# A change to a kernel

A Trainium2 kernel in raw Bass. Each change is traced through the code before it is run; then its result is given, and at the end why.

## The inputs

From the reference program:

~~~python
D_MODEL = 1024
BATCH = 1
SEQ = 256
DEPTH = 2
CHUNK = 64
N_LEFT_CHUNKS = 8
BAND = (N_LEFT_CHUNKS + 1) * CHUNK
HEAD_DIM = 64
N_HEADS_A = 8
N_HEADS_B = 8
A_W = N_HEADS_A * HEAD_DIM
B_W = N_HEADS_B * HEAD_DIM
MIX_W = A_W + B_W
REL_CLIP = 256
Q_BLOCK = 128
LRU_WIDTH = D_MODEL
LRU_BLOCKS = 4
LRU_BLOCK_W = LRU_WIDTH // LRU_BLOCKS
CONV_WIDTH = 4
LRU_C = 8.0
D_FF = -(-(8 * D_MODEL) // (3 * 256)) * 256
RMS_EPS = 1e-6
N_ATTN_LAYERS = (DEPTH + 1) // 2
N_REC_LAYERS = DEPTH // 2
N_ATTN_HEADS = D_MODEL // HEAD_DIM
N_DIFF_HEADS = N_ATTN_HEADS // 4
DIL_GROUPS = ((128, 1), (512, 4), (2048, 16))
HEADS_PER_DIL = (N_ATTN_HEADS - N_DIFF_HEADS) // len(DIL_GROUPS)
N_DIL_HEADS = HEADS_PER_DIL * len(DIL_GROUPS)
DIL_WIDTH = N_DIL_HEADS * HEAD_DIM
DIFF_QK_DIM = HEAD_DIM // 2
DIFF_QK_WIDTH = N_DIFF_HEADS * 2 * DIFF_QK_DIM
DIFF_V_WIDTH = N_DIFF_HEADS * HEAD_DIM
ATTN_IN_WIDTH = 3 * DIL_WIDTH + 2 * DIFF_QK_WIDTH + DIFF_V_WIDTH
BLOCK = 128
HGRN_HEADS = 8
def setup_inputs(seed=0):
    out = dict(first_inputs(seed))
    for name, value in second_inputs(seed + 1).items():
        if name != "x":
            out[name + "_2"] = value
    return out
def setup_inputs(seed=0):
    import zlib
    import numpy as np
    out = dict(_drawn_inputs(seed))
    spreads = {}
    factors = {'rg_b_a': 8.0,
     'rg_b_i': 8.0,
     'attn_norm_2': 7.052,
     'dil_q_gain_2': 8.0,
     'dil_k_gain_2': 8.0,
     'diff_q_gain_2': 4.808,
     'diff_k_gain_2': 5.316,
     'diff_lambda_q2_2': 5.207,
     'diff_lambda_k2_2': 3.546,
     'diff_out_gain_2': 5.576,
     'ffn_norm_2': 3.454,
     'hgrn_norm_2': 4.36,
     'hgrn_lb_logits_2': 3.228,
     'hgrn_out_gain_2': 3.561,
     'moe_norm_2': 3.072}
    for name, (base, spread) in spreads.items():
        noise = np.random.default_rng([zlib.crc32(name.encode()), seed]).standard_normal(out[name].shape)
        drawn = base * np.exp(spread * noise) if base else spread * noise
        out[name] = __import__('jax').numpy.asarray(drawn.astype(out[name].dtype))
    for name, factor in factors.items():
        out[name] = (out[name] * factor).astype(out[name].dtype)
    return out
~~~

## The kernel

This version passes the check below. Parts that the changes do not touch are left out, as marked.

~~~python
from contextlib import ExitStack
import concourse.bass as bass
from concourse import mybir
P = 128
D = 1024
SEQ = 256
KT = D // P
TT = SEQ // P
HD = 64
KEYS = P + SEQ
N_HEADS_A = 8
N_HEADS_B = 8
# ... lines 13 to 42 left out
def build(nc, a, out):
    ctx = ExitStack()
    with ctx:
# ... lines 46 to 53 left out
        arena = sb("arena", [P, 8, 2048])
# ... lines 55 to 58 left out
        def page(i, n=1):
            if i >= 8:
                flat = ring[:, NS_EARLY:NS, :].rearrange("p s n -> p (s n)")
                return flat[:, (i - 8) * 2048:(i - 8 + n) * 2048]
            return arena[:, i:i + n, :].rearrange("p s n -> p (s n)")
        def page_r(i):
            return arena_r[i][:, :] if i < 8 else ring_r[NS_EARLY + (i - 8) // 2][i % 2][:, :]
        X = page(0).rearrange("p (t d) -> p t d", t=TT)
        XN = page(2).rearrange("p (t d) -> p t d", t=TT)
        HT = page(1).rearrange("p (k t) -> p k t", k=KT)
        HTf = page(1).rearrange("p (t k n) -> p t k n", t=TT, k=KT)
        HTl = page_r(1).rearrange("p (t k n) -> p t k n", t=TT, k=KT)
        HTh = page_r(2).rearrange("p (t k n) -> p t k n", t=TT, k=KT)
        unread = page(5).rearrange("p (t d) -> p t d", t=TT)
# ... lines 73 to 80 left out
        before = sb("before", [P, P])
# ... lines 82 to 96 left out
        wrouter = sb("wrouter", [P, KT, NE])
# ... lines 98 to 156 left out
        s_rstd = sem("s_rstd")
        s_xn = sem("s_xn")
        s_tr = sem("s_tr")
        s_hth = sem("s_hth")
        s_htl = sem("s_htl")
        w_hi = sem("w_hi")
        w_lo = sem("w_lo")
        w_used = sem("w_used")
        s_evac = sem("s_evac")
        s_y = sem("s_y")
        s_yss = sem("s_yss")
# ... lines 168 to 178 stand in the diff
                count += n
        s_g = sem("s_g")
        s_u = sem("s_u")
        s_sg = sem("s_sg")
        s_ft = sem("s_ft")
        s_v = sem("s_v")
        s_hh = sem("s_hh")
        s_h = sem("s_h")
        weights = []
        split_no = []
        def unit(shape, src, halves):
# ... lines 190 to 192 left out
        def columns_of(w, c0, halves):
            return unit(lambda v: v.rearrange("p (k n) -> p k n", k=KT),
# ... lines 195 to 224 left out
                        down[c - 1, h] = rows_pair(wd, 2 * c - 2 + h, True)
            gate[last, 0] = columns_of(wg, 512 * last, True)
            down[last - 2, 1] = rows_pair(wd, 2 * last - 3, True)
            up[last, 0] = columns_of(wu, 512 * last, True)
            for h in range(2):
                down[last - 1, h] = rows_pair(wd, 2 * last - 2 + h, True)
            down[last, 0] = rows_pair(wd, 2 * last, True)
            return gate, up, down
        A_w_in = a["attn_w_in"][0]
        R_w_in = a["rg_w_in"][0]
        E_w_in = a["attn_w_in_2"][0]
# ... lines 236 to 242 stand in the diff
        R_gate_w = [unit(lambda v: v.rearrange("p (k n) -> p k n", k=KT), a[n][0].rearrange("n (k p) j -> p (n k) j", p=P), True)
                    for n in ("rg_w_a", "rg_w_i")]
        R_plan += project(R_w_in, several("F", 256, 3), (0, 1, 2))
        R_out = project_out(a["rg_w_out"][0], raw=3)
        FFN.append(plan_ffn(a["ffn_w_gate"][1], a["ffn_w_up"][1], a["ffn_w_down"][1]))
        E_plan = project(E_w_in, several("F", 2304, 2) + several("H", 2816, 1) + several("F", 0, 6) + several("H", 1536, 3))
        E_out = project_out(a["attn_w_out_2"][0], (3, 0, 1, 2))
        FFN.append(plan_ffn(a["ffn_w_gate_2"][0], a["ffn_w_up_2"][0], a["ffn_w_down_2"][0]))
        G_plan = project(G_w_in, several("F", 1024, 4) + several("F", 0, 4) + several("H", 2048, 4) + several("F", 3072, 4))
        G_out = project_out(a["hgrn_w_out_2"][0], raw=2)
        N1 = len(weights)
# ... lines 254 to 263 left out
        def highs_to(act, last):
            while high_done[0] <= min(last, N1 - 1):
                u = high_done[0]
                high_done[0] += 1
                if split_no[u] is not None:
                    act.wait_ge(landed[u % NS_EARLY], landed_at(u))
                    nc.scalar.activation(slot_hi(u), slot_raw(u), ACT.Copy).then_inc(w_hi, 1)
        def lows_to(dve, last):
            while low_done[0] <= min(last, N1 - 1):
                u = low_done[0]
                low_done[0] += 1
                if split_no[u] is not None:
                    dve.wait_ge(w_hi, split_no[u] + 1)
                    nc.vector.tensor_tensor(slot_lo(u), slot_raw(u), slot_hi(u), ALU.subtract).then_inc(w_lo, 1)
# ... lines 278 to 282 left out
        used = lambda u: (w_used, u + 1)
# ... lines 284 to 289 left out
        y_done = lambda m, t: used(last_of[m]) if t else (s_y, m + 1)
# ... lines 291 to 306 left out
        def norm_high(act, k, t):
            if k % 2 == 0:
                act.wait_ge(s_tr, 4 * k + 2 * t + 1)
                nc.scalar.activation(half_of(HTf, t, 0), ps[:, 4 + 2 * t, :], ACT.Copy).then_inc(s_hth, 2)
                return
            for h in range(2):
                act.wait_ge(s_tr, 4 * k + 2 * t + h + 1)
                nc.scalar.activation(HTh[:, t, 4 * h:4 * h + 4, :].rearrange("p k n -> p (k n)"), ps[:, 4 + 2 * t + h, :],
                                     ACT.Copy).then_inc(s_hth, 1)
# ... lines 316 to 359 left out
        def norm_low(dve, k, t):
            if k % 2 == 0:
                dve.wait_ge(s_tr, 4 * k + 2 * t + 2)
                nc.vector.tensor_copy(half_of(HTf, t, 1), ps[:, 5 + 2 * t, :]).then_inc(s_htl, 2)
                return
            for h in range(2):
                dve.wait_ge(s_hth, 4 * k + 2 * t + h + 1)
                nc.vector.tensor_tensor(HTl[:, t, 4 * h:4 * h + 4, :].rearrange("p k n -> p (k n)"), ps[:, 4 + 2 * t + h, :],
                                        HTh[:, t, 4 * h:4 * h + 4, :].rearrange("p k n -> p (k n)"), ALU.subtract).then_inc(s_htl, 1)
# ... lines 369 to 392 left out
        def ffn_norm_scalar(act, k, first):
# ... lines 394 to 396 left out
            if has_post(k):
                highs_to(act, first + 1)
            norm_high(act, k, 0)
            highs_to(act, first + 2)
            if has_post(k):
                post_sums(act, k, 1)
                highs_to(act, first + 3)
                norm_sums(act, k, 1)
            else:
                norm_sums(act, k, 1)
                highs_to(act, first + 3)
            norm_high(act, k, 1)
        def ffn_norm_vector(dve, k, first):
# ... lines 410 to 413 left out
            if has_post(k):
                lows_to(dve, first + 1)
            norm_low(dve, k, 0)
            lows_to(dve, first + 1)
            if has_post(k):
                lows_to(dve, first + 2)
                post_gain(dve, k, 1)
                residual(dve, k, 1)
                lows_to(dve, first + 3)
                normalise_tokens(dve, k, 1)
            else:
                residual(dve, k, 1)
                lows_to(dve, first + 2)
                normalise_tokens(dve, k, 1)
                lows_to(dve, first + 3)
            norm_low(dve, k, 1)
        def by_columns(pe, u, bank, fs=(0, 1), ts=(0, 1), second=None):
            ts = slice(ts[0], ts[-1] + 1)
            w = slot_raw(u).rearrange("p (k n) -> p k n", k=KT)
            for f in fs:
                o = bank[:, f * SEQ:(f + 1) * SEQ].rearrange("p (t n) -> p t n", t=TT)[:, ts, :]
                for kt in range(KT):
                    if second and f == fs[0] and kt == KT // 2:
                        pe.wait_ge(*second)
                    mm = nc.tensor.matmul(o, w[:, kt, f * P:f * P + P], HTf[:, ts, kt, :], start=(kt == 0), stop=(kt == KT - 1))
            return mm
        def by_columns_split(pe, u, bank, xh, xl, fs=(0, 1)):
            wh, wl = (v.rearrange("p (k n) -> p k n", k=KT) for v in (slot_hi(u), slot_lo(u)))
            for f in fs:
                o, cs = bank[:, f * SEQ:(f + 1) * SEQ].rearrange("p (t n) -> p t n", t=TT), slice(f * P, f * P + P)
                for kt in range(KT):
                    nc.tensor.matmul(o, wh[:, kt, cs], xh[:, :, kt, :], start=(kt == 0), stop=False)
                    nc.tensor.matmul(o, wh[:, kt, cs], xl[:, :, kt, :], start=False, stop=False)
                    mm = nc.tensor.matmul(o, wl[:, kt, cs], xh[:, :, kt, :], start=False, stop=(kt == KT - 1))
            return mm
        def by_tokens_split(pe, u, bank, xh, xl, ts=(0, 1)):
            wh, wl = (v.rearrange("p (k n) -> p k n", k=KT) for v in (slot_hi(u), slot_lo(u)))
            for t in ts:
                o = bank[:, t * 256:(t + 1) * 256]
                for kt in range(KT):
                    nc.tensor.matmul(o, xh[:, t, kt, :], wh[:, kt, :], start=(kt == 0), stop=False)
                    nc.tensor.matmul(o, xh[:, t, kt, :], wl[:, kt, :], start=False, stop=False)
                    mm = nc.tensor.matmul(o, xl[:, t, kt, :], wh[:, kt, :], start=False, stop=(kt == KT - 1))
            return mm
        def by_tokens(pe, u, bank, ts=(0, 1), second=None):
            w = slot_raw(u).rearrange("p (k n) -> p k n", k=KT)
            for t in ts:
                for kt in range(KT):
                    if second and t == ts[0] and kt == KT // 2:
                        pe.wait_ge(*second)
                    mm = nc.tensor.matmul(bank[:, t * 256:(t + 1) * 256], HTf[:, t, kt, :], w[:, kt, :],
                                          start=(kt == 0), stop=(kt == KT - 1))
            return mm
        def first_tokens(pe, k, pairs):
            for t in range(TT):
                for n, (u, bank, how) in enumerate(pairs):
# ... lines 470 to 473 left out
                    if n == 0:
                        pe.wait_ge(s_hth, 4 * k + 2 * t + 2)
                    mm = how(pe, u, bank, ts=(t,), second=None if n else (s_htl, 4 * k + 2 * t + 2))
                    if t:
                        mm.then_inc(w_used, 1)
        first_units = lambda plan, n: [(plan[j][1], ps[:, j, :], by_tokens if plan[j][0] == "H" else by_columns) for j in range(n)]
        def unit_tensor(pe, plan, j, banks, part=None, x_split=None):
            kind, u, e = plan[j]
            if part != 1:
                weights_ready(pe, u)
                earlier = [plan[i][2] for i in range(j) if banks[i] == banks[j] and plan[i][2] is not None]
                if earlier:
                    pe.wait_ge(s_evac, earlier[-1] + 1)
            parts_ = (0, 1) if part is None else (part,)
            bank = ps[:, banks[j], :]
            if split_no[u] is not None:
                mm = (by_tokens_split if kind == "H" else by_columns_split)(pe, u, bank, *x_split, parts_)
            else:
                mm = by_tokens(pe, u, bank, ts=parts_) if kind == "H" else by_columns(pe, u, bank, fs=parts_)
            if part != 0:
                mm.then_inc(w_used, 1)
        def unit_scalar(act, plan, j, banks, dst, func=ACT.Copy, scale=1.0):
            act.wait_ge(*used(plan[j][1]))
            src = ps[:, banks[j], :]
            if plan[j][0] == "H":
# ... lines 499 to 526 left out
        hidden = [page_r(i).rearrange("p (r t n) -> p r t n", r=2, t=TT) for i in (3, 7)]
        silu = page(4)[:, 0:1024].rearrange("p (t n) -> p t n", t=TT)
        whole = page(4)[:, 1024:2048].rearrange("p (t n) -> p t n", t=TT)
# ... lines 530 to 532 left out
        gate_done = lambda n, c, t: used(FFN[n][0][c, halves_ff(c) - 1]) if t else (s_g, CHUNKS_FF * n + c + 1)
        up_done = lambda n, c, t: used(FFN[n][1][c, halves_ff(c) - 1]) if t else (s_u, CHUNKS_FF * n + c + 1)
        def ffn_tensor(pe, n):
            gate, up, down = FFN[n]
            last = CHUNKS_FF - 1
            def tokens(u, bank, c, h, t):
                weights_ready(pe, u)
                w, rows_ = width_ff(c), KT // halves_ff(c)
                wh, wl = (v.rearrange("p (k n) -> p k n", k=rows_) for v in (slot_hi(u), slot_lo(u)))
                o = ps[:, bank + t, 0:w]
                for kt in range(rows_):
                    k = rows_ * h + kt
                    nc.tensor.matmul(o, HTh[:, t, k, :], wh[:, kt, :], start=(k == 0), stop=False)
                    nc.tensor.matmul(o, HTl[:, t, k, :], wh[:, kt, :], start=False, stop=False)
                    mm = nc.tensor.matmul(o, HTh[:, t, k, :], wl[:, kt, :], start=False, stop=(k == KT - 1))
                return mm
            def gate_tokens(c, h, t):
                if c and h == 0 and t == 0:
                    pe.wait_ge(s_sg, count_ff(n, c - 1, 1))
                mm = tokens(gate[c, h], 0, c, h, t)
# ... lines 553 to 556 left out
            def up_tokens(c, h, t):
                if c and h == 0:
                    pe.wait_ge(s_h, count_ff(n, c - 1, t))
                mm = tokens(up[c, h], 2, c, h, t)
# ... lines 561 to 588 left out
            pe.wait_ge(s_htl, 4 * k + 1)
            gate_tokens(0, 0, 0)
            pe.wait_ge(s_htl, 4 * k + 2)
# ... lines 592 to 599 left out
            pe.wait_ge(s_htl, 4 * k + 3)
            gate_tokens(0, 0, 1)
            pe.wait_ge(s_htl, 4 * k + 4)
# ... lines 603 to 634 left out
        def ffn_scalar(act, n):
# ... lines 636 to 642 left out
            def high(c, t):
                act.wait_ge(s_ft, count_ff(n, c, t))
                if c >= 2:
                    act.wait_ge(*used(down[c - 2, 1]))
                w = width_ff(c)
                bank = ps[:, (0 if c == CHUNKS_FF - 1 else 2) + t, 0:w]
                nc.scalar.activation(hidden[0][:, c % 2, t, 0:w], bank, ACT.Copy).then_inc(s_hh, 1)
            for c in range(CHUNKS_FF):
                highs_to(act, gate[c, 0] + AHEAD_FF)
                if c:
                    high(c - 1, 0), high(c - 1, 1)
                if (c, 1) in gate:
                    highs_to(act, gate[c, 1] + AHEAD_FF)
                gated(c, 0), gated(c, 1)
                for h in range(halves_ff(c)):
                    highs_to(act, up[c, h] + AHEAD_FF)
                if c:
                    for h in range(2):
                        if (c - 1, h) in down:
                            highs_to(act, min(down[c - 1, h] + AHEAD_FF, down[CHUNKS_FF - 1, 0]))
            high(CHUNKS_FF - 1, 0), high(CHUNKS_FF - 1, 1)
        def ffn_vector(dve, n):
# ... lines 665 to 672 left out
            def low(c, t):
# ... lines 674 to 676 left out
                nc.vector.tensor_tensor(hidden[1][:, c % 2, t, 0:w], bank, hidden[0][:, c % 2, t, 0:w], ALU.subtract)\
                    .then_inc(s_h, 1)
            for c in range(CHUNKS_FF):
                lows_to(dve, gate[c, 0] + AHEAD_FF)
                if c:
                    low(c - 1, 0), low(c - 1, 1)
                if (c, 1) in gate:
                    lows_to(dve, gate[c, 1] + AHEAD_FF)
                for h in range(halves_ff(c)):
                    lows_to(dve, up[c, h] + AHEAD_FF)
                product(c, 0), product(c, 1)
                if c:
                    for h in range(2):
                        if (c - 1, h) in down:
                            lows_to(dve, min(down[c - 1, h] + AHEAD_FF, down[CHUNKS_FF - 1, 0]))
# ... lines 692 to 760 left out
        def params_first(dve, step):
            nc.vector.tensor_scalar(z24[:, 0:8], column("lambda", 0, 8), -1.0, None, ALU.mult)
            nc.vector.tensor_tensor(z24[:, 8:16], column("lb", 0, 8), column("lb", 8, 8), ALU.subtract)
            nc.vector.tensor_tensor(z24[:, 16:24], column("lb", 8, 8), column("lb", 0, 8), ALU.subtract)
# ... lines 765 to 772 left out
        def params_last(dve, step):
# ... lines 774 to 779 left out
            nc.vector.tensor_tensor(ln_dif, sp24[:, 8:16], sp24[:, 16:24], ALU.subtract)
            step.link(nc.vector.tensor_tensor(neg_lam, elam[:, 1:2], elam[:, 0:1], ALU.subtract))
            nc.vector.tensor_scalar(neg_lam, neg_lam, -LAM_INIT, None, ALU.add).then_inc(params_ok, 1)
        def setup_exp(act):
            act.wait_ge(params_ok, 1)
            nc.scalar.activation(e24, e24, ACT.Exp).then_inc(exp_par, 1)
            nc.scalar.activation(elam, lam2, ACT.Exp).then_inc(exp_par, 1)
        def setup_ln(act):
            act.wait_ge(exp_par, 2)
            nc.scalar.activation(e24, e24, ACT.Ln, bias=1.0).then_inc(exp_par, 1)
        QK = page(3, 2).rearrange("p (f t) -> p f t", t=SEQ)
        V = page(5).rearrange("p (t d) -> p t d", t=TT)
# ... lines 792 to 798 stand in the diff
        a_s, a_sc, a_mx, a_e, a_pn = (sem("a_" + n) for n in ("s", "sc", "mx", "e", "pn"))
        a_na, a_ln, a_sp, a_cum, a_d, a_w = (sem("a_" + n) for n in ("na", "ln", "sp", "cum", "d", "w"))
        a_t, a_pt, a_pv, a_ot = (sem("a_" + n) for n in ("t", "pt", "pv", "ot"))
        A_banks = (0, 1, 2, 3) + (0, 1) * 4
        A_head = lambda n: n + 8 if n < 8 else n - 8
        A_turn_bank = lambda n: 6 + n % 2 if n < 8 else n % 2
        def A_tensor(pe):
            pe.wait_ge(ident_ok, 1)
# ... lines 807 to 813 stand in the diff
                if m:
                    pe.wait_ge(a_sc, 2 * m)
                for c, keys in ((slice(0, P), slice(0, P)), (slice(P, KEYS), slice(0, SEQ))):
                    for n in pair_:
                        g = A_head(n)
                        fq = g // 2 if g < 8 else 8 + (g - 8) // 2
                        r = slice(HD * (n % 2), HD * (n % 2) + HD)
                        q = slice(0, P) if c.start == 0 else slice(P, SEQ)
                        mm = nc.tensor.matmul(ps[:, 4 + n % 2, c], QK[r, fq, q], QK[r, fq + 4, keys], start=True, stop=True)
                        if c.start:
                            mm.then_inc(a_s, 1)
            def turn(m):
                for n in (2 * m, 2 * m + 1):
# ... lines 827 to 834 left out
                    for c in range(3):
                        mm = nc.tensor.transpose(ps[:, A_turn_bank(n), c * P:(c + 1) * P],
                                                 A_sc[n // 4][:, n % 4, c * P:(c + 1) * P], ident[:, :])
                    mm.then_inc(a_t, 1)
            def values(m):
                pe.wait_ge(a_pt, 2 * m + 2)
                if m >= 6:
                    pe.wait_ge(s_ol, split_at["A out"] + m - 6)
# ... lines 843 to 849 left out
                        o = ps[HD * (n % 2):HD * (n % 2) + HD, 2 + m % 2, :]
                        mm = nc.tensor.matmul(o[:, t * P:SEQ], V[:, t, g * HD:(g + 1) * HD],
                                              A_pt[:, n % 2, t * SEQ:SEQ + t * P], start=(t == 0), stop=(t == 1))
                        if t:
                            mm.then_inc(a_pv, 1)
            def out(n, t):
                if t == 0:
                    pe.wait_ge(*((a_ot, 2 * n + 2) if n < 2 else (s_ol, split_at["A out"] + 2 * n - 3)))
                    pe.wait_ge(a_sc, 16)
                else:
                    pe.wait_ge(a_pt, 8)
                out_tensor(pe, A_out, 0, OT, n, t, A_split)
# ... lines 862 to 867 stand in the diff
            for m in range(4):
                half(8 + m, 0)
                if m:
                    values(m - 1)
                turn(m)
                half(8 + m, 1)
                scores(4 + m)
            values(3)
            out(0, 0)
            turn(4)
            out(1, 0)
            values(4)
            turn(5)
            out(0, 1)
            values(5)
            turn(6)
            out(1, 1)
            values(6)
            turn(7)
            out(2, 0)
            values(7)
            out(3, 0)
            out_tensor(pe, A_out, 0, OT, 2, 1, A_split)
            out_tensor(pe, A_out, 0, OT, 3, 1, A_split)
# ... lines 892 to 897 stand in the diff
            act.dma_start(wrouter[:, :, :], a["moe_w_router_2"][0].rearrange("(k p) e -> p k e", p=P)).then_inc(small_in, 16)
            def evac(j):
                if A_plan[j][0] == "H":
                    c0 = 512 + 256 * (j - 4) if j < 6 else 256 * (j - 10)
                    unit_scalar(act, A_plan, j, A_banks, V[:, :, c0:c0 + 256])
                else:
                    f = (8, 12, 10, 14, 0, 0, 0, 4, 2, 6)[j]
                    unit_scalar(act, A_plan, j, A_banks, QK[:, f:f + 2, :], scale=HD ** -0.5 if f in (8, 10, 0, 2) else 1.0)
            def softplus(b):
                act.wait_ge(a_na, b + 1)
                step.link(nc.scalar.activation(A_na, A_na, ACT.Exp))
# ... lines 909 to 913 left out
            def weights(b):
                act.wait_ge(a_d, b + 1)
                nc.scalar.activation(A_sc[b], A_sc[b], ACT.Exp).then_inc(a_w, 1)
            def exps(b):
                act.wait_ge(a_mx, b - 1)
                c0 = 4 * (b - 2)
                for i in range(4):
                    for t, c in enumerate((slice(0, P), slice(P, KEYS))):
                        ins = nc.scalar.activation(A_sc[b][:, i, c], A_sc[b][:, i, c], ACT.Exp,
                                                   bias=neg_max[:, t, c0 + i:c0 + i + 1],
                                                   accum_out=sums[:, t, c0 + i:c0 + i + 1])
                ins.then_inc(a_e, 1)
            def turned(n):
                act.wait_ge(a_t, n + 1)
                if n >= 2:
                    act.wait_ge(a_pv, n - 1)
                nc.scalar.activation(A_pt[:, n % 2, :], ps[:, A_turn_bank(n), 0:KEYS], ACT.Copy).then_inc(a_pt, 1)
            def output(q):
                act.wait_ge(a_pv, 2 * q + 2)
                if q < 4:
                    nc.scalar.activation(OT[:, q + 4, :], ps[:, 2 + q % 2, 0:SEQ], ACT.Copy).then_inc(a_ot, 1)
# ... lines 935 to 947 stand in the diff
            evac(9)
            output(1), turned(4), turned(5)
            evac(10)
            exps(2)
            output(2), turned(6), turned(7)
            evac(11)
            output(3)
            exps(3)
            for m in range(4, 8):
                if m > 4:
                    output(m - 1)
                turned(2 * m), turned(2 * m + 1)
                if m in (4, 5, 6):
                    highs_to(act, A_out[2][0] + m - 4)
            highs_to(act, A_out[2][0] + 3)
# ... lines 963 to 970 stand in the diff
                    nc.vector.tensor_tensor(A_sc[n // 4][:, n % 4, :], ps[:, 4 + n % 2, 0:KEYS], stickmask[:, :],
                                            ALU.add).then_inc(a_sc, 1)
            def biased(*ns):
                for n in ns:
                    g = A_head(n)
                    sc = A_sc[n // 4]
                    dve.wait_ge(a_s, n + 1)
                    nc.vector.tensor_tensor(sc[:, n % 4, 0:P], ps[:, 4 + n % 2, 0:P], A_bias[:, g, P:SEQ][:, ::-1], ALU.add)
                    nc.vector.tensor_tensor(sc[:, n % 4, P:KEYS], ps[:, 4 + n % 2, P:KEYS], A_bias[:, g, P:KEYS][:, ::-1],
                                            ALU.add).then_inc(a_sc, 1)
            def minus_abs(b):
# ... lines 982 to 984 left out
                nc.vector.scalar_tensor_tensor(A_na, A_sc[b], -1.0, A_sc[b], ALU.mult, ALU.min).then_inc(a_na, 1)
            def softplus(b):
                dve.wait_ge(a_ln, b + 1)
                nc.vector.scalar_tensor_tensor(A_na, A_sc[b], 0.0, A_na, ALU.max, ALU.add).then_inc(a_sp, 1)
# ... lines 989 to 995 left out
            def log_weights(b):
                dve.wait_ge(a_cum, b + 1)
                nc.vector.tensor_tensor(A_sc[b], A_sc[b], A_na, ALU.subtract).then_inc(a_d, 1)
            def maxima(b):
                dve.wait_ge(a_sc, 4 * b + 4)
                c = slice(4 * (b - 2), 4 * (b - 2) + 4)
                nc.vector.tensor_reduce(neg_max[:, 0, c], A_sc[b][:, :, 0:P], AX.X, ALU.max, negate=True)
                nc.vector.tensor_reduce(neg_max[:, 1, c], A_sc[b][:, :, P:KEYS], AX.X, ALU.max, negate=True).then_inc(a_mx, 1)
            def normalised(b):
                c0 = 4 * (b - 2)
                dve.wait_ge(a_e, b - 1)
                r = sums[:, :, c0:c0 + 4]
                step.link(nc.vector.reciprocal(r, r))
                for i in range(4):
                    for t, c in enumerate((slice(0, P), slice(P, KEYS))):
                        w = A_sc[b][:, i, c]
# ... lines 1012 to 1027 stand in the diff
            biased(8)
# ... lines 1029 to 1038 stand in the diff
            maxima(3)
            params_last(dve, step)
            normalised(3)
            def output_low(q):
                dve.wait_ge(s_oh, split_at["A out"] + q - 4)
                nc.vector.tensor_tensor(A_split[1][:, q - 4, :], ps[:, 2 + q % 2, 0:SEQ], A_split[0][:, q - 4, :],
                                        ALU.subtract).then_inc(s_ol, 1)
            lows_to(dve, A_out[2][0])
            output_low(4)
            lows_to(dve, A_out[3][0])
            output_low(5)
            lows_to(dve, A_out[3][0] + 1)
            output_low(6)
            output_low(7)
            lows_to(dve, A_out[3][0] + 2)
# ... lines 1054 to 1064 left out
        tiles = lambda i: page(i).rearrange("p (f t) -> p f t", f=KT)
# ... lines 1066 to 1068 left out
        R_split = [page_r(9)[:, 1024 * v:1024 * v + 1024].rearrange("p (f t) -> p f t", t=SEQ) for v in range(2)]
        R_tokens = (HTh, page_r(9).rearrange("p (t k n) -> p t k n", t=TT, k=KT))
        R_conv = [page_r(i).rearrange("p (f t) -> p f t", f=KT) for i in (3, 4)]
        r_x, r_xc, r_gates, r_sig, r_ix, r_tau, r_exp, r_mult, r_one, r_u, r_h, r_y = (
            sem("r_" + n) for n in ("x", "xc", "gates", "sig", "ix", "tau", "exp", "mult", "one", "u", "h", "y"))
        def R_tensor(pe):
            first_tokens(pe, 2, first_units(R_plan, 3))
            w = [[v(u).rearrange("p (k n) -> p k n", k=KT) for v in (slot_hi, slot_lo)] for u in R_gate_w]
            def gates(u):
                pe.wait_ge(s_ol, split_at["R conv"] + u)
                for j in (2 * u, 2 * u + 1):
# ... lines 1080 to 1082 left out
                    for i in range(2):
# ... lines 1084 to 1091 left out
                        if j == KT - 1:
                            mm.then_inc(w_used, 1)
                    if j < KT - 1:
                        mm.then_inc(r_gates, 1)
            def project_split(j):
                unit_tensor(pe, R_plan, j, R_banks, x_split=R_tokens)
            pe.wait_ge(s_ol, split_at["R tokens"])
# ... lines 1099 to 1108 left out
            pe.wait_ge(r_sig, KT)
            for n in range(4):
                pe.wait_ge(r_y, n + 1)
                if n == 3:
                    pe.wait_ge(s_ol, split_at["R out"])
                out_tensor(pe, R_out, 1, R_y, n, 0, R_split)
            out_last_tokens(pe, R_out, 1, R_y, R_split)
        gates_done = lambda j: (r_gates, j + 1) if j < KT - 1 else used(R_gate_w[1])
        def R_scalar(act, step):
            norm_scalar(act, 2)
            def last_tap(j):
                act.wait_ge(*used(R_plan[j][1]))
                for f in range(2):
                    ins = nc.scalar.activation(R_xc[:, 2 * j + f, :], ps[:, j, f * SEQ:(f + 1) * SEQ], ACT.Identity,
                                               bias=column("conv_b", 2 * j + f),
                                               scale=column("conv_w", TAPS * KT + 2 * j + f))
                ins.then_inc(r_x, 1)
            def conv_high(u):
                act.wait_ge(r_xc, u + 1)
                nc.scalar.activation(R_conv[0][:, 2 * u:2 * u + 2, :], R_xc[:, 2 * u:2 * u + 2, :], ACT.Copy).then_inc(s_oh, 1)
            act.wait_ge(s_hth, 4 * 2 + 4)
            act.wait_ge(s_htl, 4 * 2 + 4)
            nc.scalar.activation(R_tokens[0], HTf, ACT.Copy).then_inc(s_oh, 1)
            highs_to(act, R_plan[4][1])
            last_tap(0)
            last_tap(1)
            highs_to(act, R_gate_w[0])
            last_tap(2)
            highs_to(act, R_gate_w[1])
            conv_high(0), conv_high(1), conv_high(2)
            last_tap(3)
            highs_to(act, R_plan[6][1])
            conv_high(3)
            for h in range(2):
                if h:
                    highs_to(act, R_plan[7][1])
# ... lines 1145 to 1162 left out
            highs_to(act, R_out[3][0])
            act.wait_ge(r_y, 4)
            nc.scalar.activation(R_split[0][:, 2:4, :], R_y[:, 6:8, :], ACT.Copy).then_inc(s_oh, 1)
            highs_to(act, R_out[3][0] + 1)
        def R_vector(dve, step):
            norm_vector(dve, 2)
            def conv(u):
                dve.wait_ge(r_x, u + 1)
                for k in (2, 1, 0):
                    late = TAPS - k
                    for f in range(2):
                        v = R_xc[:, 2 * u + f, late:]
                        ins = nc.vector.scalar_tensor_tensor(v, ps[:, u, f * SEQ:(f + 1) * SEQ - late],
                                                             column("conv_w", k * KT + 2 * u + f), v, ALU.mult, ALU.add)
# ... lines 1177 to 1179 left out
            def conv_low(u):
                dve.wait_ge(s_oh, split_at["R conv"] + u)
                c = slice(2 * u, 2 * u + 2)
                nc.vector.tensor_tensor(R_conv[1][:, c, :], R_xc[:, c, :], R_conv[0][:, c, :], ALU.subtract).then_inc(s_ol, 1)
            dve.wait_ge(s_oh, split_at["R tokens"])
            nc.vector.tensor_tensor(R_tokens[1], HTf, R_tokens[0], ALU.subtract).then_inc(s_ol, 1)
            lows_to(dve, R_plan[3][1])
            conv(0)
            lows_to(dve, R_plan[4][1])
            conv(1)
            conv(2)
            lows_to(dve, R_gate_w[1])
            conv_low(0), conv_low(1)
            conv(3)
            conv_low(2), conv_low(3)
            lows_to(dve, R_plan[6][1])
            distances_vector(dve, step)
            for h in range(2):
                if h:
                    lows_to(dve, R_plan[7][1])
# ... lines 1200 to 1220 left out
            dve.wait_ge(s_oh, split_at["R out"])
            nc.vector.tensor_tensor(R_split[1][:, 2:4, :], R_y[:, 6:8, :], R_split[0][:, 2:4, :], ALU.subtract).then_inc(s_ol, 1)
            lows_to(dve, R_out[3][0] + 1)
        E_sc = [page(i)[:, c:c + 3 * KEYS].rearrange("p (n k) -> p n k", n=3) for i, c in ((7, 0), (8, 0), (2, 0), (9, 2 * KEYS))]
        E_pt = page(9)[:, 0:2 * KEYS].rearrange("p (n k) -> p n k", n=2)
        E_sq = page(10).rearrange("p (n k) -> p n k", k=512)
        E_pt_odd = page(10)[:, 1024:1024 + 2 * KEYS].rearrange("p (n k) -> p n k", n=2)
        E_rs = page(11).rearrange("p (n k) -> p n k", k=512)
# ... lines 1229 to 1246 left out
        def E_tensor(pe):
            first_tokens(pe, 4, first_units(E_plan, 4))
            pe.wait_ge(const_ok, 2)
            def half(j, part):
                unit_tensor(pe, E_plan, j, E_banks, part)
# ... lines 1252 to 1372 left out
        def E_scalar(act, step):
# ... lines 1374 to 1382 left out
            def evac(j):
                if E_plan[j][0] == "F":
                    i = E_norm_unit.index(j)
                    unit_scalar(act, E_plan, j, E_banks, QK[:, E_row[i]:E_row[i] + 2, :])
                    squares(i)
                else:
                    c0 = 768 if j == 2 else 256 * (j - 9)
                    unit_scalar(act, E_plan, j, E_banks, V[:, :, c0:c0 + 256])
# ... lines 1391 to 1405 left out
            def turned(c):
# ... lines 1407 to 1409 left out
                nc.scalar.activation(turned_to(c), ps[:, 6 + c % 2, 0:KEYS], ACT.Copy).then_inc(e_pt, 1)
            def output(x):
# ... lines 1412 to 1414 left out
                nc.scalar.activation(OT[r, head // 2, :], ps[r, 3, 0:SEQ], ACT.Copy).then_inc(e_ot, 1)
            def pair_output(p):
                x, n = pair_of(p)
                act.wait_ge(e_pv, pair_head(p) + 2)
                nc.scalar.activation(OT[:, heads_of(x)[n] // 2, :], ps[:, 2 + p % 2, 0:SEQ], ACT.Copy).then_inc(e_ot, 1)
            for j in range(4):
                evac(j)
            root(0), root(1)
            evac(4)
            root(2)
            evac(5)
            root(3)
            exps(0)
            evac(6)
# ... lines 1429 to 1431 left out
            evac(7)
# ... lines 1433 to 1436 left out
            evac(8)
# ... lines 1438 to 1442 left out
            evac(9)
            output(2)
            turned(3)
            evac(10)
# ... lines 1447 to 1452 left out
            evac(11)
# ... lines 1454 to 1469 left out
            highs_to(act, E_out[3][0] + 1)
        def E_vector(dve, step):
# ... lines 1472 to 1550 left out
            lows_to(dve, E_out[3][0] + 1)
        G_q, G_k, G_b, G_g, G_o = (tiles(i) for i in (3, 4, 5, 7, 3))
        G_v = page(6).rearrange("p (t d) -> p t d", t=TT)
        G_ls, G_mx, G_ad = (page(i).rearrange("p (u n) -> p u n", u=4) for i in (9, 10, 11))
        G_sq = page(5).rearrange("p (u n) -> p u n", u=4)
        G_pr = page(9, 2).rearrange("p (r n t) -> p r n t", r=4, n=4)
        G_e = page(11).rearrange("p (r n t) -> p r n t", r=2, n=4)
        G_tmp = page(8)
# ... lines 1559 to 1561 left out
        G_rs = page(4).rearrange("p (u n) -> p u n", u=4)
        G_split = [page_r(9)[:, 1024 * v:1024 * v + 1024].rearrange("p (f t) -> p f t", t=SEQ) for v in range(2)]
# ... lines 1564 to 1572 left out
        def G_tensor(pe):
            first_tokens(pe, 6, first_units(G_plan, 4))
            def half(j, part=None):
                unit_tensor(pe, G_plan, j, G_banks, part)
# ... lines 1577 to 1638 left out
            for n in range(4):
                pe.wait_ge(g_y, n + 1)
                if n >= 2:
                    pe.wait_ge(s_ol, split_at["G out"] + n - 2)
                out_tensor(pe, G_out, 3, G_o, n, 0, G_split)
            out_last_tokens(pe, G_out, 3, G_o, G_split)
        def G_scalar(act, step):
# ... lines 1646 to 1683 left out
            def keys(h):
# ... lines 1685 to 1687 left out
                nc.scalar.activation(G_ks[:, h % 2], ps[:, 5, 0:SEQ].rearrange("p (t k) -> p t k", t=TT), ACT.Copy)\
                    .then_inc(g_ks, 1)
            def output(h):
                act.wait_ge(g_o, h + 1)
                nc.scalar.activation(G_o[:, h, :], ps[:, 7, 0:SEQ], ACT.Copy).then_inc(g_oc, 1)
            def evac(j):
                if j < 12:
                    unit_scalar(act, G_plan, j, G_banks, G_v[:, :, (j - 8) * 256:(j - 7) * 256])
                else:
                    unit_scalar(act, G_plan, j, G_banks, G_g[:, 2 * (j - 12):2 * (j - 12) + 2, :], ACT.Sigmoid)
            exps(0)
            exps(1)
            evac(8)
            for i in range(HG + 2):
                if i % 2:
                    evac(9 + i // 2)
# ... lines 1704 to 1713 left out
            evac(14)
# ... lines 1715 to 1721 left out
            evac(15)
            for n in range(2, 4):
                act.wait_ge(g_y, n + 1)
                nc.scalar.activation(G_split[0][:, 2 * n - 4:2 * n - 2, :], G_o[:, 2 * n:2 * n + 2, :], ACT.Copy).then_inc(s_oh, 1)
            highs_to(act, G_out[3][0])
        def G_vector(dve, step):
# ... lines 1728 to 1732 left out
            for u in range(4):
                ls, mx, ad, f2 = G_ls[:, u, :], G_mx[:, u, :], G_ad[:, u, :], pair(G_b, u)
                dve.wait_ge(g_ln, u + 1)
                nc.vector.scalar_tensor_tensor(ls, f2, 0.0, ls, ALU.min, ALU.subtract).then_inc(g_ls, 1)
# ... lines 1737 to 1744 left out
                nc.vector.tensor_tensor(ls, ls, f2, ALU.subtract).then_inc(g_kk, 1)
# ... lines 1746 to 1755 left out
            def exponents(h):
# ... lines 1757 to 1761 left out
                nc.vector.tensor_tensor(chunks(e[:, 0]), b, b[:, :, CHUNK // 2:CHUNK // 2 + 1].to_broadcast([P, 4, CHUNK]),
                                        ALU.subtract)
                nc.vector.tensor_tensor(chunks(e[:, 2]), b[:, :, CHUNK - 1:CHUNK].to_broadcast([P, 4, CHUNK]), b,
                                        ALU.subtract).then_inc(g_d, 1)
# ... lines 1766 to 1816 left out
            for n in range(2, 4):
                dve.wait_ge(s_oh, split_at["G out"] + n - 2)
                nc.vector.tensor_tensor(G_split[1][:, 2 * n - 4:2 * n - 2, :], G_o[:, 2 * n:2 * n + 2, :],
                                        G_split[0][:, 2 * n - 4:2 * n - 2, :], ALU.subtract).then_inc(s_ol, 1)
            lows_to(dve, G_out[3][0])
# ... lines 1822 to 1827 left out
        XTE = page_r(1).rearrange("p (v k j) -> p v k j", v=2, k=KT)
        XNl = page_r(4).rearrange("p (t d) -> p t d", t=TT)
        XNh = page_r(7).rearrange("p (t d) -> p t d", t=TT)
        M_sg = page(3)[:, 0:1024]
        M_h = page(3)[:, 1024:2048].rearrange("p (r n) -> p r n", r=2)
        M_hT = page_r(4).rearrange("p (r v f j) -> p r v f j", r=2, v=2, f=4)
        M_y = page_r(5).rearrange("p (v d) -> p v d", v=2)
        XS = gpre[:, :]
        M_made = gpost[:, :]
        M_back = [page(i)[:, t * D:(t + 1) * D] for i in (2, 7) for t in range(TT)]
        M_sel = page_r(6)[:, 0:TT * CAP].rearrange("p (t j) -> p t j", t=TT)
        M_selT = page_r(6)[:, 256:256 + SEQ]
        ident_r = page_r(6)[:, 512:512 + P]
# ... lines 1841 to 1843 left out
        m_hi, m_lo, m_used = (sem("m_" + n) for n in ("hi", "lo", "used"))
# ... lines 1845 to 1875 left out
        def split_high(act, i, k):
            act.wait_ge(landed[slot_of(k)], 16 * M_per_slot * i + (M_n0[slot_of(k)] + 16 * (k // NS + 1)))
            nc.scalar.activation(unit_parts(k)[0], ring[:, slot_of(k), 0:2048], ACT.Copy).then_inc(m_hi, 1)
        def split_low(dve, i, k):
            dve.wait_ge(m_hi, NU * i + (k + 1))
            high, low = unit_parts(k)
            nc.vector.tensor_tensor(low, ring[:, slot_of(k), 0:2048], high, ALU.subtract).then_inc(m_lo, 1)
# ... lines 1883 to 1894 left out
        def M_tensor(pe):
            pe.wait_ge(small_in, 16 * 5)
            for t in range(TT):
# ... lines 1898 to 1902 left out
                for kt in range(KT):
                    mm = nc.tensor.matmul(ps[:, 0, t * 6 * NE:(t + 1) * 6 * NE].rearrange("p (r e) -> p r e", e=NE),
                                          HT[:, kt, t * P:(t + 1) * P],
                                          wrouter[:, kt:kt + 1, :].to_broadcast([P, 6, NE]), start=(kt == 0), stop=(kt == KT - 1))
# ... lines 1907 to 1932 left out
            def columns_unit(i, k):
# ... lines 1934 to 1939 left out
                for c in range(len(chunks_of(p))):
                    for kt in range(rows_):
                        mm = product(pe, ps[:, 2 * kind + c, :], XTE, rows_ * q + kt,
                                     [v[:, kt, c * 512:(c + 1) * 512] for v in w],
                                     rows_ * q + kt == 0, rows_ * q + kt == KT - 1)
# ... lines 1945 to 1995 left out
        def M_scalar(act, step):
            split_high(act, 0, 0)
            for t in range(TT):
                norm_sums(act, 7, t)
                act.wait_ge(s_xn, 4 * 7 + 2 * t + 2)
                nc.scalar.activation(XNh[:, t, :], XN[:, t, :], ACT.Copy).then_inc(m_nh, 1)
# ... lines 2002 to 2006 left out
            def tokens_high(half, bank):
                nc.scalar.activation(XTE[:, 0, 4 * half:4 * half + 4].rearrange("p k j -> p (k j)"),
                                     ps[:, bank, :], ACT.Copy).then_inc(m_xh, 1)
            def turned_high(i, c):
                act.wait_ge(m_tt, 7 * i + (c + 1))
                nc.scalar.activation(M_hT[:, c % 2, 0].rearrange("p f j -> p (f j)"), ps[:, 4, :], ACT.Copy).then_inc(m_hh, 1)
# ... lines 2013 to 2022 left out
            def expert_pass(i, last=False):
# ... lines 2024 to 2038 left out
                if not last:
                    nc.scalar.activation(M_made.rearrange("p (h n) -> p h n", h=2), ps[:, 5:7, :], ACT.Copy).then_inc(m_y, 1)
                    return
                for h in range(2):
                    nc.scalar.activation(M_y[:, 0, 512 * h:512 * h + 512], ps[:, 5 + h, :], ACT.Copy).then_inc(m_yh, 1)
# ... lines 2044 to 2046 left out
        def M_vector(dve, step):
            split_low(dve, 0, 0)
            for t in range(TT):
# ... lines 2050 to 2056 left out
                nc.vector.tensor_tensor(XNl[:, t, :], XN[:, t, :], XNh[:, t, :], ALU.subtract).then_inc(m_nl, 1)
# ... lines 2058 to 2060 left out
            for k, onehot in enumerate((OH0, OH1)):
                step.link(nc.vector.tensor_reduce(M_top[:, k], src, AX.X, ALU.max))
                if k == 1:
                    nc.vector.tensor_tensor(M_w[:, 1], M_top[:, 1], M_top[:, 0], ALU.subtract).then_inc(m_top, 1)
# ... lines 2065 to 2087 left out
            def turned_low(i, c):
                dve.wait_ge(m_hh, 7 * i + (c + 1))
                high = M_hT[:, c % 2, 0].rearrange("p f j -> p (f j)")
                nc.vector.tensor_tensor(M_hT[:, c % 2, 1].rearrange("p f j -> p (f j)"), ps[:, 4, :], high, ALU.subtract)\
# ... lines 2092 to 2122 left out
            def expert_pass(i, last=False):
                for k in range(NU):
# ... lines 2125 to 2133 left out
                    for half in range(2):
                        if k == TOKENS_AT + 1 + 2 * half and not last:
                            dve.wait_ge(m_xh, 2 * i + (3 + half))
                            high = XTE[:, 0, 4 * half:4 * half + 4].rearrange("p k j -> p (k j)")
                            nc.vector.tensor_tensor(XTE[:, 1, 4 * half:4 * half + 4].rearrange("p k j -> p (k j)"),
                                                    ps[:, TOKENS_BANK[half], :], high, ALU.subtract).then_inc(m_xl, 1)
# ... lines 2140 to 2148 left out
            for h in range(2):
                d = slice(512 * h, 512 * h + 512)
                dve.wait_ge(m_yh, h + 1)
                nc.vector.tensor_tensor(M_y[:, 1, d], ps[:, 5 + h, :], M_y[:, 0, d], ALU.subtract).then_inc(m_yl, 1)
# ... lines 2153 to 2200 left out
        def _(sp):
            x_rows = a["x"][0].rearrange("(t p) d -> p t d", p=P)
            sp.dma_start(X[:, 0, :], x_rows[:, 0, :]).then_inc(x_in[0], 16)
            for u, (shape, src) in enumerate(weights):
                if u == 1:
                    sp.dma_start(X[:, 1, :], x_rows[:, 1, :]).then_inc(x_in[1], 16)
                if u >= NS_EARLY:
                    sp.wait_ge(*used(u - NS_EARLY))
# ... lines 2209 to 2223 left out
            for k in range(NU):
                if k < NS_EARLY:
                    sp.wait_ge(*used(N1 - NS_EARLY + k))
                elif k < NS:
                    sp.wait_ge(*used(N1 - 1))
# ... lines 2229 to 2251 left out
        def _(pool):
# ... lines 2253 to 2263 left out
            for k in range(1, 8):
# ... lines 2265 to 2273 left out
                if k in (1, 3, 5):
                    for b in range(3 * (k // 2), 3 * (k // 2) + 3):
                        pool.wait_ge(*used(FFN[k // 2][0][b % 3 + 1, 0]))
# ... lines 2277 to 2326 left out
~~~

## The check

Each version is built for the chip and then run in the instruction-level simulator with its race detector on. The run must end, and the outputs must be finite and agree with the reference within bounds. A version can fail by a data race, a semaphore race, a deadlock, NaN or inf, wrong values, a read of memory that it has not written, or a refusal by the build. The simulator fills memory that was never written with NaN and refuses most reads of bytes that still belong to an earlier tile.

## Change 1, to the kernel above

~~~diff
--- before.py
+++ after.py
@@ -168,11 +168,11 @@
         s_yg = sem("s_yg")
         s_yrstd = sem("s_yrstd")
         s_x = sem("s_x")
-        unsplit = ("A tokens", "E tokens", "G tokens")
+        unsplit = ("E tokens", "G tokens")
         s_oh = sem("s_oh")
         s_ol = sem("s_ol")
         split_at, count = {}, 0
-        for part, n in (("A tokens", 1), ("A out", 4), ("R tokens", 1), ("R conv", 4), ("R out", 1), ("E tokens", 1), ("G tokens", 1),
+        for part, n in (("A tokens", 2), ("A out", 4), ("R tokens", 1), ("R conv", 4), ("R out", 1), ("E tokens", 1), ("G tokens", 1),
                         ("G out", 2)):
             if part not in unsplit:
                 split_at[part] = count + 1
@@ -236,7 +236,7 @@
         G_w_in = a["hgrn_w_in_2"][0]
         several = lambda kind, c0, n: [(c0 + 256 * i, kind) for i in range(n)]
         A_plan = project(A_w_in, [(c, "F") for c in (1536, 2048, 1792, 2304)] + several("H", 2560, 2)
-                         + [(c, "F") for c in (0, 512, 256, 768)] + several("H", 1024, 2))
+                         + [(c, "F") for c in (0, 512, 256, 768)] + several("H", 1024, 2), tuple(range(4, 12)))
         A_out = project_out(a["attn_w_out"][0], (2, 3, 0, 1), raw=2)
         FFN = [plan_ffn(a["ffn_w_gate"][0], a["ffn_w_up"][0], a["ffn_w_down"][0])]
         R_plan = project(R_w_in, several("X", 1024, 4) + several("F", 0, 1), (3, 4))
@@ -792,7 +792,8 @@
         OT = page(6).rearrange("p (f t) -> p f t", t=SEQ)
         A_split = [page_r(i)[:, 0:1024].rearrange("p (f t) -> p f t", t=SEQ) for i in (6, 3)]
         four = lambda pg: pg[:, 0:4 * KEYS].rearrange("p (h k) -> p h k", h=4)
-        A_sc = [four(page(i)) for i in (7, 10, 11, 2)]
+        A_sc = [four(page(i)) for i in (7, 10, 11, 7)]
+        A_lows = [page_r(i).rearrange("p (t k n) -> p t k n", t=TT, k=KT) for i in (6, 1)]
         A_na = dist[:, :, :]
         A_bias = page(8, 2)[:, 0:8 * KEYS].rearrange("p (h k) -> p h k", h=8)
         A_pt = page(8, 2)[:, 8 * KEYS:10 * KEYS].rearrange("p (h k) -> p h k", h=2)
@@ -807,7 +808,7 @@
             keep_busy(18, 7)
             norm_turn(pe, 0, 0)
             def half(j, part):
-                unit_tensor(pe, A_plan, j, A_banks, part)
+                unit_tensor(pe, A_plan, j, A_banks, part, (HTh, A_lows[j > 4]))
             def scores(m):
                 pair_ = (2 * m, 2 * m + 1)
                 pe.wait_ge(s_evac, (2, 2, 4, 4, 8, 8, 10, 10)[m])
@@ -862,6 +863,8 @@
             first_tokens(pe, 0, first_units(A_plan, 4))
             setup_tensor(pe)
             for m in range(4):
+                if m < 2:
+                    pe.wait_ge(s_ol, split_at["A tokens"] + m)
                 half(4 + m, 0)
                 half(4 + m, 1)
                 scores(m)
@@ -892,6 +895,8 @@
             norm_turn(pe, 1, 0)
         def A_scalar(act, step):
             norm_scalar(act, 0)
+            act.wait_ge(s_htl, 4)
+            nc.scalar.activation(HTh, HTf, ACT.Copy).then_inc(s_oh, 2)
             setup_loads(act, row_loads)
             for i, name in enumerate(lam_names):
                 act.dma_start(lamv[:, i, :], a[name][0].partition_broadcast(P)).then_inc(small_in, 16)
@@ -935,13 +940,25 @@
                 else:
                     act.wait_ge(a_sc, 16)
                     nc.scalar.activation(A_split[0][:, q - 4, :], ps[:, 2 + q % 2, 0:SEQ], ACT.Copy).then_inc(s_oh, 1)
-            for j in range(6):
-                evac(j)
+            unit_high = lambda j: highs_to(act, A_plan[j][1])
+            evac(0)
+            unit_high(4)
+            evac(1), evac(2)
+            unit_high(5)
+            evac(3)
+            unit_high(7)
+            evac(4)
+            unit_high(8)
+            evac(5)
+            unit_high(9)
             softplus(0)
-            evac(6), evac(7)
+            evac(6)
+            unit_high(10)
+            evac(7)
             weights(0)
             turned(0), turned(1)
             softplus(1)
+            unit_high(11)
             evac(8)
             output(0), turned(2), turned(3)
             weights(1)
@@ -963,8 +980,15 @@
             output(7)
         def A_vector(dve, step):
             norm_vector(dve, 0)
+            unit_low = lambda j: lows_to(dve, A_plan[j][1])
+            dve.wait_ge(s_oh, split_at["A tokens"])
+            nc.vector.tensor_tensor(A_lows[0], HTf, HTh, ALU.subtract).then_inc(s_ol, 1)
+            unit_low(4)
             columns_vector(dve, step)
             params_first(dve, step)
+            dve.wait_ge(*used(A_plan[3][1]))
+            nc.vector.tensor_tensor(A_lows[1], HTf, HTh, ALU.subtract).then_inc(s_ol, 1)
+            unit_low(5)
             def stick_scores(*ns):
                 for n in ns:
                     dve.wait_ge(a_s, n + 1)
@@ -1012,16 +1036,21 @@
                         ins = nc.vector.tensor_scalar(w, w, sums[:, t, c0 + i:c0 + i + 1], None, ALU.mult)
                 ins.then_inc(a_pn, 1)
             dve.wait_ge(mask_ok, 1)
-            stick_scores(0, 1, 2, 3)
+            stick_scores(0, 1)
+            unit_low(7)
+            stick_scores(2, 3)
             minus_abs(0)
+            unit_low(8)
             stick_scores(4)
             softplus(0)
             stick_scores(5)
             stick_sums(0)
+            log_weights(0)
+            unit_low(9)
             stick_scores(6)
-            log_weights(0)
             stick_scores(7)
             minus_abs(1)
+            unit_low(10)
             dve.wait_ge(side_in, 16)
             nc.vector.memset(A_bias[0:CHUNK, :, P:P + CHUNK], -MASKED).then_inc(bias_ok, 1)
             dve.wait_ge(bias_ok, 1)
@@ -1029,10 +1058,12 @@
             softplus(1)
             biased(9)
             stick_sums(1)
+            log_weights(1)
+            unit_low(11)
             biased(10)
-            log_weights(1)
             biased(11)
             maxima(2)
+            dve.wait_ge(a_t, 4)
             biased(12, 13)
             normalised(2)
             biased(14, 15)
~~~

### Trace

1. Diff, in order.
- `unsplit` loses "A tokens", whose count becomes 2. This moves every `split_at` value on `s_oh`/`s_ol`.
- `A_plan` gets the split tuple 4..11.
- `A_sc[3]` moves from page 2 to page 7. New `A_lows` lie on pages 6 and 1.
- `half` passes `(HTh, A_lows[j > 4])`.
- PE waits `s_ol` for m = 0 and 1.
- ACT copies `HTf` into `HTh` (page 1 to page 2) and adds 2 to `s_oh`.
- ACT interleaves `unit_high` with the evacuations.
- DVE writes `A_lows[0]` and `A_lows[1]` and calls `unit_low(4)` and `unit_low(5)`.
- DVE interleaves `unit_low(7..11)`, moves `log_weights`, and waits `a_t` 4 before `biased(12, 13)`.

2. Semaphore counts. `split_at["A tokens"]` is 1 and "A out" starts at 3. On `s_oh` the single copy takes 0 to 2, so DVE's wait for 1 is met only by that copy. On `s_ol`, `A_lows[0]` gives 1 and `A_lows[1]` gives 2. PE waits 1 before `half(4, 0)` and 2 before `half(5, 0)`. The first output part waits 3 on both. The numbers agree.

3. Page 7. `A_sc[0]` holds n = 0..3 and `A_sc[3]` holds n = 12..15. Does `biased(12)` overwrite weights still to be transposed? `turn(0)` and `turn(1)` read n = 0..3, and each head ends in `mm.then_inc(a_t, 1)`. The new `dve.wait_ge(a_t, 4)` covers all four. The overwrite is closed by that line.

4. Pages 1, 2 and 6. `A_lows[1]` overwrites `HTf` in place, element for element. The first four units read `HTf` on PE. At t = 1 `first_tokens` increments `w_used` for n = 0..3 in turn, and DVE waits `used(A_plan[3][1])`, so those reads are over. ACT's read of `HTf` is over too, since DVE already waited `s_oh`. `A_lows[0]` on page 6 is read only by unit 4. `OT` is first written after `a_pv` 2, which comes from PE matmuls later than unit 4, and the Trainium skill says matmuls complete in program order. `HTh` overlays `XN`; `s_htl` 4 needs `s_tr` 4, so the transposes of `XN` are done.

5. Deadlock over the new weight splits. `unit_high(4)` follows `evac(0)`, which waits `used` of unit 0. DVE `unit_low(5)` needs high 5, issued after `evac(2)`. `unit_low(7)` follows scores of n = 0, 1, which need `s_evac` 2 and `half(4)`; highs 6 and 7 follow `evac(3)`. Unit 8's high follows `evac(4)`, 9's follows `evac(5)`, 10's follows `evac(6)`, and 11's follows ACT `softplus(1)`. For unit 10, DVE waits after `minus_abs(1)`, while ACT reached high 10 before `weights(0)`. For unit 11, DVE first needs `a_ln` 2 from `softplus(1)`, which needs `a_na` 2, already given. ACT `turned(0), turned(1)` need `turn(0)`, which needs `weights(0)`, which needs `log_weights(0)`, now before `stick_scores(6)`.

6. Last trips. `turn(2)` needs `weights(1)` and so `log_weights(1)`, now ahead of `biased(10)`. `scores(6)` needs `s_evac` 10, from `evac(9)` after `weights(1)`, and `a_sc` 12. DVE's `a_t` 4 comes from `turn(1)`, ahead of `scores(6)`. No cycle shows. The ring depth is in unprinted lines; `landed` for u needs `used(u - NS_EARLY)`, and with a depth of four each needed unit has been used by then.

7. Operands. `by_columns_split` and `by_tokens_split` index `xh[:, :, kt, :]` and `xl[:, t, kt, :]`; `HTh` and both lows have shape (t, k, n). `highs_to` writes only `slot_hi(u)` after `landed`. The lows follow `w_hi`. `by_columns_split` receives `parts_` as `fs` and `by_tokens_split` as `ts`, which matches the unsplit forms. These are legal.

8. The new ACT copy beside its neighbours. Who writes `HTf` for k = 0? `norm_low` writes half 1 on DVE: `nc.vector.tensor_copy(half_of(HTf, t, 1), ...).then_inc(s_htl, 2)`. `norm_high` writes half 0 on ACT: `nc.scalar.activation(half_of(HTf, t, 0), ps[:, 4 + 2 * t, :], ACT.Copy).then_inc(s_hth, 2)`. The added lines are `act.wait_ge(s_htl, 4)` and then `nc.scalar.activation(HTh, HTf, ACT.Copy)`. The copy reads both halves, and the wait counts DVE's halves only. What orders ACT's own write at t = 1 before the read?

9. Test for an indirect order. `s_htl` reaches 4 from `norm_low(dve, 0, 1)`, which for even k waits only `s_tr` 4. That is PE's transpose count, and neither transpose waits for ACT's write of half 0 at t = 1. ACT's write waits `s_tr` 3. So `s_htl` 4 can arrive while the ACT write is in flight. Issue order on ACT is not enough: the Trainium skill's VectorE page reports that a same-engine read after write without a semaphore can be stale, and names a ScalarE accumulator output used as the next scale among the cases. The in-order queue does not close it.

10. Could `norm_scalar` end in the missing wait? Its body is not printed. The same construction in `R_scalar` calls `norm_scalar(act, 2)` and, before copying `HTf`, states both `act.wait_ge(s_hth, 4 * 2 + 4)` and `act.wait_ge(s_htl, 4 * 2 + 4)`. Elsewhere some same-engine dependences are carried by `step.link`. For k = 0 the counterpart would be `s_hth` 4, and the changed code has no such line. The write of `HTf` half 0 for t = 1 and the read by the `HTh` copy are left unordered.

11. Weighing. Counts, overlays and the wait graph hold in the printed lines. The uncovered pair is ACT's write of half 0 and ACT's read into `HTh`, at the start of the kernel and on every schedule. The race detector is expected to report it before any value is compared. The remaining doubt is an unseen wait at the end of `norm_scalar`. The forecast is a data race.

Verdict before the run: it fails with a data race (chance of passing: 14 in 100).

### Result

The version failed with a data race.

~~~text
RaceCondition: Single-core race (core 0)
READ(arena) without proper synchronization with prior op WRITE(arena) which is Activation instruction #5, but this READ is only synchronized with Activation instructions through #4.
Prior Instruction I-1192 : ACT Activation out=[dt.float32@arena_set+3072:[[16384, 128], [1, 512]]] in=[dt.float32@ps_set+3072:[[4096, 128], [1, 512]], 0, 1, 0] func=ActivationFunctionType.Copy  update:S[s_hth]+=2
Current Instruction I-1194 : ACT Activation out=[dt.float32r@arena_r2_65_set:[[2048, 128], [1, 2048]]] in=[dt.float32@arena_set+2048:[[16384, 128], [1, 2048]], 0, 1, 0] func=ActivationFunctionType.Copy  update:S[s_oh]+=2
~~~

## Trying a fix

Steps 8 to 10 found this fault. I-1192 is ACT's write of `HTf` half 0 for t = 1, bringing `s_hth` to 4; I-1194 is the copy into `HTh`, known complete only through Activation #4. The repair must supply the missing `s_hth` wait.

~~~diff
--- before.py
+++ after.py
@@ -897,4 +897,5 @@
             norm_scalar(act, 0)
             act.wait_ge(s_htl, 4)
+            act.wait_ge(s_hth, 4)
             nc.scalar.activation(HTh, HTf, ACT.Copy).then_inc(s_oh, 2)
             setup_loads(act, row_loads)
~~~

For k = 0 `norm_high` adds 2 to `s_hth` at each t, so 4 counts both ACT halves and is reached before the copy with no new dependence on another engine. DVE's later reads follow through `s_oh`. No count or space changes. The risk is a second fault hidden behind this early stop, in the reuse of pages 6 and 7 or in the weight splits against left-out lines; the printed waits appear to hold, so passing is likelier than not. Chance of passing: 77 in 100.

The patched version passed the check.

The pass confirms that the order missing before the copy was ACT's own, and that no second fault lay behind it for the check; the patched version was not run on a chip. The patch cures the fault and keeps the whole change. The try's words "known complete only through Activation #4" are loose: the message says that the read by I-1194 is synchronised with ACT's instructions only through #4, while the write I-1192 is #5.

## Why change 1 failed

The deciding rule comes from the message: an ACT read must be synchronised with the earlier ACT write of the same bytes, and queue order does not count. Before the change, the printed lines of `A_scalar` had no ACT read of `HTf`. The one in `R_scalar` waits both semaphores, and the PE readers wait `s_hth` and `s_htl` in `first_tokens`.

Harm on a chip is unclear: the stale same-engine reads measured on the Trainium skill's VectorE page are of a one-column result used as the next operation's scalar operand and of the tail of a tile just written, while this copy reaches the written columns 1024 elements into its stream.

The trace in hindsight. The forecast of a data race was right. Steps 8 and 9 decided it and hold: they split `HTf` by writer and showed that the wait on DVE's count says nothing of ACT's last write. Step 10 rested on the unprinted body of `norm_scalar`; the message settles that no wait there covered that write. Step 6's "with a depth of four" was a guess about unprinted lines, which the runs do not confirm as a number. The patched version passed, so the page reuse, counts and wait graph of steps 2 to 6 gave the check nothing to report.

To carry over. When a change adds a read of a buffer, check that the read is ordered after every write of its bytes, the reading engine's own writes included, by a wait on the writer's semaphore, through a chain of waits that already covers that write, or, for the reading engine's own writes, by an explicit drain.
